# Up-projection start-up: two low-half splits of the Strassen operands moved from Vector to GpSimd, with the Vector and Scalar orders around them and the hidden-sum steps rearranged

A Trainium2 kernel in raw Bass, reviewed for correctness before it was run.

## The reference

~~~python
import math
import jax
import jax.numpy as jnp
from jax import lax
import numpy as np
D_MODEL = 1024
BATCH = 1
SEQ = 1024
DEPTH = 1
DEC_BATCH = 8
DEC_SEQ = 4
PAST_LEN = 512
PAGE_SIZE = 128
SSM_WIDTH = D_MODEL // 2
SSM_GROUP = 16
N_SSM_GROUPS = SSM_WIDTH // SSM_GROUP
SSM_STATE = 64
N_HEADS = 8
HEAD_DIM = 64
ATTN_WIDTH = N_HEADS * HEAD_DIM
N_IDX_HEADS = 8
IDX_DIM = 64
TOPK_MAX = 256
Q_BLOCK = 128
N_BUCKETS = 32
MAX_DISTANCE = 128
D_FF = 4 * D_MODEL
EPS = 1e-6
IN_SPLITS = (SSM_WIDTH, ATTN_WIDTH, ATTN_WIDTH, ATTN_WIDTH, N_IDX_HEADS * IDX_DIM, IDX_DIM, N_IDX_HEADS, D_MODEL, D_MODEL)
D_IN = SSM_WIDTH + 3 * ATTN_WIDTH + N_IDX_HEADS * IDX_DIM + IDX_DIM + N_IDX_HEADS + 2 * D_MODEL
kernel_name = 'hybrid_s5_dsa_gated_decode_step'
def _split_offsets():
    offs, acc = [], 0
    for w in IN_SPLITS[:-1]:
        acc += w
        offs.append(acc)
    return offs
def rms_norm(x, g):
    xf = x.astype(jnp.float32)
    y = xf * lax.rsqrt(jnp.mean(xf * xf, axis=-1, keepdims=True) + EPS)
    return (y * g.astype(jnp.float32)).astype(x.dtype)
def project_inputs(x, norm1_g, w_in, q_norm_g, k_norm_g):
    B, T, _ = x.shape
    h = rms_norm(x, norm1_g)
    z = jnp.einsum('btd,de->bte', h, w_in)
    u, q, k, v, qi, ki, wi, g_ssm, g_attn = jnp.split(z, _split_offsets(), axis=-1)
    q = rms_norm(q.reshape(B, T, N_HEADS, HEAD_DIM), q_norm_g)
    k = rms_norm(k.reshape(B, T, N_HEADS, HEAD_DIM), k_norm_g)
    v = v.reshape(B, T, N_HEADS, HEAD_DIM)
    qi = qi.reshape(B, T, N_IDX_HEADS, IDX_DIM)
    return u, q, k, v, qi, ki, wi, g_ssm, g_attn
def zoh_discretize(a_re, a_im, log_dt, b_re, b_im):
    f32 = jnp.float32
    a_re = a_re.astype(f32)
    a_im = a_im.astype(f32)
    dt = jnp.exp(log_dt.astype(f32))[:, None]
    mag = jnp.exp(a_re * dt)
    ab_re = mag * jnp.cos(a_im * dt)
    ab_im = mag * jnp.sin(a_im * dt)
    den = a_re * a_re + a_im * a_im
    f_re = ((ab_re - 1.0) * a_re + ab_im * a_im) / den
    f_im = (ab_im * a_re - (ab_re - 1.0) * a_im) / den
    b_re = b_re.astype(f32)
    b_im = b_im.astype(f32)
    bb_re = f_re[..., None] * b_re - f_im[..., None] * b_im
    bb_im = f_re[..., None] * b_im + f_im[..., None] * b_re
    return ab_re, ab_im, bb_re, bb_im
def _ssm_combine(e1, e2):
    ar1, ai1, br1, bi1 = e1
    ar2, ai2, br2, bi2 = e2
    return (ar2 * ar1 - ai2 * ai1,
            ar2 * ai1 + ai2 * ar1,
            ar2 * br1 - ai2 * bi1 + br2,
            ar2 * bi1 + ai2 * br1 + bi2)
def ssm_branch(u, h0_re, h0_im, a_re, a_im, log_dt, b_re, b_im, c_re, c_im, d_skip, w_glu):
    B, T, _ = u.shape
    f32 = jnp.float32
    ab_re, ab_im, bb_re, bb_im = zoh_discretize(a_re, a_im, log_dt, b_re, b_im)
    ug = u.astype(f32).reshape(B, T, N_SSM_GROUPS, SSM_GROUP)
    bu_re = jnp.einsum('btgi,gpi->btgp', ug, bb_re)
    bu_im = jnp.einsum('btgi,gpi->btgp', ug, bb_im)
    h0_re = h0_re.astype(f32)
    h0_im = h0_im.astype(f32)
    bu_re = bu_re.at[:, 0].add(ab_re * h0_re - ab_im * h0_im)
    bu_im = bu_im.at[:, 0].add(ab_re * h0_im + ab_im * h0_re)
    a_r = jnp.broadcast_to(ab_re, bu_re.shape)
    a_i = jnp.broadcast_to(ab_im, bu_im.shape)
    _, _, h_re, h_im = lax.associative_scan(_ssm_combine, (a_r, a_i, bu_re, bu_im), axis=1)
    y = (jnp.einsum('btgp,gip->btgi', h_re, c_re.astype(f32))
         - jnp.einsum('btgp,gip->btgi', h_im, c_im.astype(f32))
         + d_skip.astype(f32).reshape(N_SSM_GROUPS, SSM_GROUP) * ug)
    y = jax.nn.gelu(y.reshape(B, T, SSM_WIDTH))
    y = y * jax.nn.sigmoid(y @ w_glu.astype(f32))
    return y.astype(u.dtype), h_re[:, -1], h_im[:, -1]
def t5_bucket(dist):
    n = jnp.maximum(dist, 0)
    max_exact = N_BUCKETS // 2
    nf = jnp.maximum(n, 1).astype(jnp.float32)
    large = max_exact + (jnp.log(nf / max_exact) / math.log(MAX_DISTANCE / max_exact)
                         * (N_BUCKETS - max_exact)).astype(jnp.int32)
    large = jnp.minimum(large, N_BUCKETS - 1)
    return jnp.where(n < max_exact, n, large)
def indexer_scores(qi, wi, ki):
    s = jax.nn.relu(jnp.einsum('bthd,bsd->bths', qi, ki).astype(jnp.float32) * IDX_DIM ** -0.5)
    return jnp.einsum('bths,bth->bts', s, wi.astype(jnp.float32) * N_IDX_HEADS ** -0.5)
def attend_selected(q, k_sel, v_sel, sel_idx, q_pos, rel_bias):
    dist = q_pos[None, :, None] - sel_idx
    valid = dist >= 0
    bias = rel_bias.astype(jnp.float32)[t5_bucket(dist)]
    logits = jnp.einsum('bthd,btkhd->bthk', q, k_sel).astype(jnp.float32) * HEAD_DIM ** -0.5
    logits = logits + jnp.swapaxes(bias, -1, -2)
    logits = jnp.where(valid[:, :, None, :], logits, -jnp.inf)
    p = jax.nn.softmax(logits, axis=-1)
    return jnp.einsum('bthk,btkhd->bthd', p.astype(v_sel.dtype), v_sel)
def prompt_sparse_attention(q, k, v, qi, wi, ki, rel_bias):
    B, L = q.shape[:2]
    topk = min(TOPK_MAX, L // 4)
    n_blocks = L // Q_BLOCK
    key_pos = jnp.arange(L, dtype=jnp.int32)
    b_ix = jnp.arange(B)[:, None, None]
    def block(bi):
        t0 = bi * Q_BLOCK
        qb = lax.dynamic_slice_in_dim(q, t0, Q_BLOCK, axis=1)
        qib = lax.dynamic_slice_in_dim(qi, t0, Q_BLOCK, axis=1)
        wib = lax.dynamic_slice_in_dim(wi, t0, Q_BLOCK, axis=1)
        q_pos = t0 + jnp.arange(Q_BLOCK, dtype=jnp.int32)
        sc = indexer_scores(qib, wib, ki)
        sc = jnp.where(key_pos[None, None, :] <= q_pos[None, :, None], sc, -jnp.inf)
        _, idx = lax.top_k(sc, topk)
        return attend_selected(qb, k[b_ix, idx], v[b_ix, idx], idx, q_pos, rel_bias)
    out = lax.map(block, jnp.arange(n_blocks, dtype=jnp.int32))
    return jnp.moveaxis(out, 0, 1).reshape(B, L, ATTN_WIDTH)
def sample_sparse_attention(layer, q, k_new, v_new, qi, wi, ki_new, cache_k, cache_v, cache_kidx, page_table, rel_bias):
    DB, T = q.shape[:2]
    n_pages = page_table.shape[1]
    past = n_pages * PAGE_SIZE
    L = past + T
    topk = min(TOPK_MAX, L // 4)
    ki_past = cache_kidx[layer, page_table].reshape(DB, past, IDX_DIM)
    ki_all = jnp.concatenate([ki_past, ki_new.astype(ki_past.dtype)], axis=1)
    q_pos = past + jnp.arange(T, dtype=jnp.int32)
    sc = indexer_scores(qi, wi, ki_all)
    sc = jnp.where(jnp.arange(L, dtype=jnp.int32)[None, None, :] <= q_pos[None, :, None], sc, -jnp.inf)
    _, idx = lax.top_k(sc, topk)
    b_ix = jnp.arange(DB)[:, None, None]
    in_past = (idx < past)[..., None, None]
    pidx = jnp.minimum(idx, past - 1)
    phys = page_table[b_ix, pidx // PAGE_SIZE]
    off = pidx % PAGE_SIZE
    nidx = jnp.clip(idx - past, 0, T - 1)
    k_sel = jnp.where(in_past, cache_k[layer, phys, off], k_new[b_ix, nidx])
    v_sel = jnp.where(in_past, cache_v[layer, phys, off], v_new[b_ix, nidx])
    out = attend_selected(q, k_sel, v_sel, idx, q_pos, rel_bias)
    return out.reshape(DB, T, ATTN_WIDTH)
def merge_and_ffn(x, y_ssm, y_attn, g_ssm, g_attn, w_ssm_out, w_attn_out, w_o, norm2_g, w_up, w_down):
    mix = jax.nn.sigmoid(g_ssm) * (y_ssm @ w_ssm_out) + jax.nn.sigmoid(g_attn) * (y_attn @ w_attn_out)
    x = x + mix @ w_o
    h = rms_norm(x, norm2_g)
    return x + jnp.square(jax.nn.relu(h @ w_up)) @ w_down
def setup_inputs(seed: int = 0) -> dict:
    key = jax.random.key(seed)
    ks = iter(jax.random.split(key, 32))
    f32 = jnp.float32
    n_pages = PAST_LEN // PAGE_SIZE
    n_used = DEC_BATCH * n_pages
    n_phys = (n_used * 5 + 3) // 4
    def nrm(shape, scale):
        return jax.random.normal(next(ks), shape, f32) * scale
    x_prompt = nrm((BATCH, SEQ, D_MODEL), 1.0)
    x_sample = nrm((DEC_BATCH, DEC_SEQ, D_MODEL), 1.0)
    cache_k = nrm((DEPTH, n_phys, PAGE_SIZE, N_HEADS, HEAD_DIM), 1.0)
    cache_v = nrm((DEPTH, n_phys, PAGE_SIZE, N_HEADS, HEAD_DIM), 1.0)
    cache_kidx = nrm((DEPTH, n_phys, PAGE_SIZE, IDX_DIM), 1.0)
    state_ssm_re = nrm((DEPTH, DEC_BATCH, N_SSM_GROUPS, SSM_STATE), 1.0)
    state_ssm_im = nrm((DEPTH, DEC_BATCH, N_SSM_GROUPS, SSM_STATE), 1.0)
    page_table = jax.random.permutation(next(ks), n_phys)[:n_used].reshape(DEC_BATCH, n_pages).astype(jnp.int32)
    rel_bias = nrm((N_BUCKETS, N_HEADS), 0.5)
    norm1_g = 1.0 + nrm((DEPTH, D_MODEL), 0.02)
    w_in = nrm((DEPTH, D_MODEL, D_IN), D_MODEL ** -0.5)
    q_norm_g = 1.0 + nrm((DEPTH, HEAD_DIM), 0.02)
    k_norm_g = 1.0 + nrm((DEPTH, HEAD_DIM), 0.02)
    n_idx = jnp.arange(SSM_STATE, dtype=f32)
    ssm_a_re = -0.5 + nrm((DEPTH, N_SSM_GROUPS, SSM_STATE), 0.01)
    ssm_a_im = jnp.pi * n_idx + nrm((DEPTH, N_SSM_GROUPS, SSM_STATE), 0.01)
    ssm_log_dt = jax.random.uniform(next(ks), (DEPTH, N_SSM_GROUPS), f32, math.log(1e-3), math.log(1e-1))
    ssm_b_re = nrm((DEPTH, N_SSM_GROUPS, SSM_STATE, SSM_GROUP), (2 * SSM_GROUP) ** -0.5)
    ssm_b_im = nrm((DEPTH, N_SSM_GROUPS, SSM_STATE, SSM_GROUP), (2 * SSM_GROUP) ** -0.5)
    ssm_c_re = nrm((DEPTH, N_SSM_GROUPS, SSM_GROUP, SSM_STATE), (2 * SSM_STATE) ** -0.5)
    ssm_c_im = nrm((DEPTH, N_SSM_GROUPS, SSM_GROUP, SSM_STATE), (2 * SSM_STATE) ** -0.5)
    ssm_d = nrm((DEPTH, SSM_WIDTH), 0.5)
    w_glu = nrm((DEPTH, SSM_WIDTH, SSM_WIDTH), SSM_WIDTH ** -0.5)
    w_ssm_out = nrm((DEPTH, SSM_WIDTH, D_MODEL), SSM_WIDTH ** -0.5)
    w_attn_out = nrm((DEPTH, ATTN_WIDTH, D_MODEL), ATTN_WIDTH ** -0.5)
    w_o = nrm((DEPTH, D_MODEL, D_MODEL), D_MODEL ** -0.5)
    norm2_g = 1.0 + nrm((DEPTH, D_MODEL), 0.02)
    w_up = nrm((DEPTH, D_MODEL, D_FF), D_MODEL ** -0.5)
    w_down = nrm((DEPTH, D_FF, D_MODEL), D_FF ** -0.5)
    return {'x_prompt': x_prompt, 'x_sample': x_sample, 'cache_k': cache_k, 'cache_v': cache_v,
            'cache_kidx': cache_kidx, 'state_ssm_re': state_ssm_re, 'state_ssm_im': state_ssm_im,
            'page_table': page_table, 'rel_bias': rel_bias, 'norm1_g': norm1_g, 'w_in': w_in,
            'q_norm_g': q_norm_g, 'k_norm_g': k_norm_g, 'ssm_a_re': ssm_a_re, 'ssm_a_im': ssm_a_im,
            'ssm_log_dt': ssm_log_dt, 'ssm_b_re': ssm_b_re, 'ssm_b_im': ssm_b_im, 'ssm_c_re': ssm_c_re,
            'ssm_c_im': ssm_c_im, 'ssm_d': ssm_d, 'w_glu': w_glu, 'w_ssm_out': w_ssm_out,
            'w_attn_out': w_attn_out, 'w_o': w_o, 'norm2_g': norm2_g, 'w_up': w_up, 'w_down': w_down}
def reference(x_prompt, x_sample, cache_k, cache_v, cache_kidx, state_ssm_re, state_ssm_im, page_table,
              rel_bias, norm1_g, w_in, q_norm_g, k_norm_g, ssm_a_re, ssm_a_im, ssm_log_dt, ssm_b_re, ssm_b_im,
              ssm_c_re, ssm_c_im, ssm_d, w_glu, w_ssm_out, w_attn_out, w_o, norm2_g, w_up, w_down):
    xp, xs = x_prompt, x_sample
    B = xp.shape[0]
    kp_l, vp_l, kip_l, srp_l, sip_l = [], [], [], [], []
    ks_l, vs_l, kis_l, srs_l, sis_l = [], [], [], [], []
    for layer in range(DEPTH):
        ssm_params = (ssm_a_re[layer], ssm_a_im[layer], ssm_log_dt[layer], ssm_b_re[layer], ssm_b_im[layer],
                      ssm_c_re[layer], ssm_c_im[layer], ssm_d[layer], w_glu[layer])
        out_params = (w_ssm_out[layer], w_attn_out[layer], w_o[layer], norm2_g[layer], w_up[layer], w_down[layer])
        u, q, k, v, qi, ki, wi, g_s, g_a = project_inputs(xp, norm1_g[layer], w_in[layer], q_norm_g[layer], k_norm_g[layer])
        h0 = jnp.zeros((B, N_SSM_GROUPS, SSM_STATE), jnp.float32)
        y_s, h_re, h_im = ssm_branch(u, h0, h0, *ssm_params)
        y_a = prompt_sparse_attention(q, k, v, qi, wi, ki, rel_bias)
        xp = merge_and_ffn(xp, y_s, y_a, g_s, g_a, *out_params)
        kp_l.append(k)
        vp_l.append(v)
        kip_l.append(ki)
        srp_l.append(h_re)
        sip_l.append(h_im)
        u, q, k, v, qi, ki, wi, g_s, g_a = project_inputs(xs, norm1_g[layer], w_in[layer], q_norm_g[layer], k_norm_g[layer])
        y_s, h_re, h_im = ssm_branch(u, state_ssm_re[layer], state_ssm_im[layer], *ssm_params)
        y_a = sample_sparse_attention(layer, q, k, v, qi, wi, ki, cache_k, cache_v, cache_kidx, page_table, rel_bias)
        xs = merge_and_ffn(xs, y_s, y_a, g_s, g_a, *out_params)
        ks_l.append(k)
        vs_l.append(v)
        kis_l.append(ki)
        srs_l.append(h_re)
        sis_l.append(h_im)
    return (xp, xs,
            jnp.stack(kp_l), jnp.stack(vp_l), jnp.stack(kip_l), jnp.stack(srp_l), jnp.stack(sip_l),
            jnp.stack(ks_l), jnp.stack(vs_l), jnp.stack(kis_l), jnp.stack(srs_l), jnp.stack(sis_l))
_drawn_inputs = setup_inputs
def setup_inputs(seed=0):
    import zlib
    import numpy as np
    out = dict(_drawn_inputs(seed))
    spreads = {}
    factors = {'norm1_g': 2.82, 'q_norm_g': 8.0, 'k_norm_g': 3.131, 'ssm_a_re': 4.026, 'norm2_g': 3.116}
    for name, (base, spread) in spreads.items():
        noise = np.random.default_rng([zlib.crc32(name.encode()), seed]).standard_normal(out[name].shape)
        drawn = base * np.exp(spread * noise) if base else spread * noise
        out[name] = jnp.asarray(drawn.astype(out[name].dtype))
    for name, factor in factors.items():
        out[name] = (out[name] * factor).astype(out[name].dtype)
    return out
~~~

## The kernel before

This version passed the check below.

Parts that the change does not touch are left out, as marked.

~~~python
import math
from contextlib import ExitStack
import numpy as np
import concourse.bass as bass
from concourse import mybir
P = 128
D = 1024
KD = D // P
SEQ = 1024
NB, NS = 8, 4
T = SEQ + NB * NS
NT = SEQ // P + 1
H, HD = 8, 64
AW = H * HD
G, GI, SP_ = 32, 16, 64
GP = G // 2
L = 8
NC = SEQ // L
UC = NC + 1 + 2 * NB
YC = NC + 1 + NB
SC = UC + 1
PAST, PAGE = 512, 128
NPG = PAST // PAGE
LS = PAST + NS
FF = 4 * D
EPS = 1e-6
TOPK, TOPKS = 256, LS // 4
NBUCK = 32
OFF_U, OFF_Q, OFF_K, OFF_V, OFF_QI, OFF_KI, OFF_G = 0, 512, 1024, 1536, 2048, 2560, 2632
TH = T // 3
NEG = 1e38
HIDE = 1e30
FIRST = TOPK // P
TWOPI = 2 * math.pi
# ... lines 35 to 37 left out
MAGIC = 1.5 * 2 ** 23
PICLAMP = 3.1415925
ARENA_AT = 16512
WORDS = 53200
# ... lines 42 to 45 left out
ALU = mybir.AluOpType
ACT = mybir.ActivationFunctionType
AX = mybir.AxisListType
# ... lines 49 to 66 left out
def hybrid_kernel(nc, a, outs):
    (y_prompt, y_sample, nk_p, nv_p, nki_p, sre_p, sim_p, nk_s, nv_s, nki_s, sre_s, sim_s) = outs
    ctx = ExitStack()
    psum = ctx.enter_context(nc.psum_tensor("psum", [P, 8, 512], F32))
    def sem(name):
        return nc.alloc_semaphore(name=name)
# ... lines 73 to 99 left out
    def scratch(name, shape):
        return nc.dram_tensor(name, shape, F32, kind="Internal").ap()
# ... lines 102 to 125 left out
    WC = 256
# ... lines 127 to 130 left out
    S = view(31896, 2, GP, SC)
    Uc = view(36568, G, UC)
    BT = view(41208, GP, 2, 2, SP_)
    w_in = a["w_in"].rearrange("l (k p) e -> p (l k) e", p=P)
    CHUNKS = [(OFF_U, WC), (OFF_U + WC, WC), (OFF_KI, P), (OFF_QI, WC), (OFF_QI + WC, WC), (OFF_V, WC), (OFF_V + WC, WC)]
# ... lines 136 to 156 left out
    NX = 8
# ... lines 158 to 160 left out
    SD = 4
    scaled = view(27288, SD, 4, P)
    uTm = view(41208, 4, L, UC)
    BA = view(45860, 2, GP, L, GI)
# ... lines 165 to 184 left out
    VSETS = [(h, g0, min(3, GP - g0)) for g0 in range(0, GP, 3) for h in range(2)]
# ... lines 186 to 190 left out
    SC_AT = 45860
# ... lines 192 to 197 left out
    SC_WORDS = at + LS
# ... lines 199 to 203 left out
    BG = 4
    NG = NB // BG
    HR = H * NS
    qiT = view(36568, 4, T)
    PB = [g * BG + s for s in range(BG) for g in range(NG)]
# ... lines 209 to 215 left out
    R = view(50600, 2, SEQ)
# ... lines 217 to 229 left out
    UNITS = [(i, h) for i in range(FIRST, NT - 1) for h in range(H)]
    PAIRS = len(UNITS) // 2 + 1
    SAMPLE = PAIRS - 2
    V_STEPS = [(n, k) for n in range(1, NT) for k in range(KD)]
    V_OF_PAIR = []
    for pair in range(PAIRS):
        take = (3, 3, 2)[pair % 3] if pair < 21 else (2, 2, 0, 4)[pair - 21]
        V_OF_PAIR.append(V_STEPS[:take])
        V_STEPS = V_STEPS[take:]
    assert not V_STEPS
    UC_EARLY = 2 * T // UC
    SUMS = 2 * ((2 * SAMPLE + 1) % 3)
    PAGE_OF_PAIR = {3 + 2 * n: n for n in range(NB)}
    def ring_of(p):
        return p if p < 2 * SAMPLE else p + 2
    UU = [(0, 0), (1, 0), (0, 1), (1, 1), (2, 0), (3, 0), (0, 2), (1, 2), (2, 1), (3, 1), (2, 2), (3, 2)]
    U_OF_W0 = 8
    PARS = 14
    with nc.Block() as block:
# ... lines 249 to 303 left out
        def _(sp):
            def load_x(i):
                src = a["x_prompt"][0, i * P:(i + 1) * P, :] if i < NT - 1 else \
                    a["x_sample"].rearrange("b t d -> (b t) d")
                sp.dma_start(xt[i % NX][0:tw(i), :], src).then_inc(x_in[i % NX], 16)
            load_x(0)
            load_x(1)
# ... lines 311 to 966 left out
    M = view(40952, G, P)
# ... lines 968 to 990 left out
    WIDE = NT - 3
    wide_masks = view(50600 + sc_off[WIDE] // 2, (keys_of(WIDE) + keys_of(WIDE + 1)) // 2)
    NTK = NT - FIRST
# ... lines 994 to 1002 left out
    ONE_ULP = 2.0 ** -24 * (1 + 2.0 ** -12)
    ACT_TILES = (3, 6, 7)
    ALONE = 3
# ... lines 1006 to 1022 left out
    GJ = [(c, m, t3) for c in range(8) for m in range(2) for t3 in range(3)]
    QJ = [(which, c, i) for which in range(2) for c in range(2) for i in range(NT)]
    LJ = [(m, t3) for t3 in range(3) for m in range(4)]
    VA = 3
# ... lines 1027 to 1033 left out
    BANKS = 6
    SCAN_AT = 11
    def k_stores(n, slot):
        return len([m for m in range(2 * NT, n) if m % 3 == slot])
    with nc.Block() as block:
# ... lines 1039 to 1136 left out
        def _(pool):
            tt = nc.gpsimd.tensor_tensor
            chain = [0]
            def link(ins):
# ... lines 1141 to 1150 left out
            for r, (x, y, op) in enumerate(((start[0], start[1], ALU.subtract), (start[1], start[0], ALU.add))):
                link(tt(t1, a4[0], x, ALU.mult))
                link(tt(t2, a4[1], y, ALU.mult))
                link(tt(t1, t1, t2, op))
                link(tt(ends[:, r].rearrange("p b g -> p g b"), t1, late[r], ALU.add))
            link(pool.memset(turn[:, 0, :, 0:1], 1.0))
            link(pool.memset(turn[:, 1, :, 0:1], 0.0))
            for k in range(7):
# ... lines 1159 to 1167 left out
                t1, t2 = (x[:, 0:GP * n].rearrange("p (g c) -> p g c", c=n) for x in turn_t)
                link(tt(t1, fr, er, ALU.mult))
                link(tt(t2, fi, ei, ALU.mult))
                link(tt(turn[:, 0, :, lo + 1:2 * lo], t1, t2, ALU.subtract))
                link(tt(t1, fr, ei, ALU.mult))
                link(tt(t2, fi, er, ALU.mult))
                link(tt(turn[:, 1, :, lo + 1:2 * lo], t1, t2, ALU.add))
            pool.memset(mark, 0.0).then_inc(turned, 1)
            for n in range(9, 13):
# ... lines 1177 to 1181 left out
            for z in range(2):
                pool.wait_ge(wg_hi_done, z + 1)
                tt(wglu_lo[:, 2 * z:2 * z + 2], wglu[:, 2 * z:2 * z + 2], f32(wglu_hi[z]), ALU.subtract).then_inc(wg_lo_done, 1)
            pool.wait_ge(y2_hi_done, 1)
            tt(y2_lo[0], y2[:, :, 0:TH], f32(y2_hi[0]), ALU.subtract).then_inc(y2_lo0_done, 1)
        @block.scalar
        def _(act):
# ... lines 1189 to 1555 left out
    PAIRS = [(i, m) for i in range(NT - 1) for m in range(4)]
    NPAIR = len(PAIRS)
    WIDE_ROWS = 4
    U_WIDE = 4 * WIDE_ROWS
    ON_ACT, ON_DVE = 0, 1
# ... lines 1561 to 1894 left out
    TURNS = (0, 1, 5)
# ... lines 1896 to 2148 left out
    WQ = 256
# ... lines 2150 to 2157 left out
    XAHEAD = 5
# ... lines 2159 to 2163 left out
    MJ = [(m, t3) for m in range(KD) for t3 in range(3)]
# ... lines 2165 to 2247 left out
    TQ, TF = T // 4, T // 2
# ... lines 2249 to 2254 left out
    PJ = [(0, q) for q in range(4)] + [(1, q) for q in range(4)] + [(2, 0), (2, 1), (3, 0), (3, 1), (2, 2), (3, 2), (2, 3), (3, 3)]
    OJ = [(c, q, z) for c, q in PJ for z in range(2)]
    RESID = {0: 1, 1: 2, 3: 3, 4: 4, 5: 5, 6: 6, 7: 7, 8: 8, 9: 9, 10: 10, 11: 11}
    XG = NT // 3 * P
    x1_dram = scratch("x1_dram", [P, KD, T])
    B11, B21, B22, T2, T1, T3, T4 = range(7)
    A11, A12, A22, S1, S2, S3, S4 = range(7)
    X, Y, Z, W = range(4)
    PROD = {1: (A11, B11, X), 2: (A12, B21, X), 3: (S4, B22, W), 4: (A22, T4, Z),
            5: (S1, T1, W), 6: (S2, T2, Y), 7: (S3, T3, Z)}
    FIRSTS = (1, 5, 6, 7)
    KH = KD // 2
    B_AT = (10648, 14872, 19096, 23320, 27544, 31768, 35992)
    bh = [view_r(f"b_hi{j}", at, KH, TF) for j, at in enumerate(B_AT)]
    bl = [view_r(f"b_lo{j}", at + KH * TF, KH, TF) for j, at in enumerate(B_AT)]
    t2raw = view(B_AT[T4] + KH * TF, KH, TF)
    halves = (slice(0, TQ), slice(TQ, TF))
    def h2(r, s):
        return xT[:, KH * r:KH * (r + 1), TF * s:TF * (s + 1)]
    FC = 256
    NCH = FF // FC
    NE = 5
    EJ = [(0, 1), (1, 1), (0, 2), (1, 2), (2, 1), (3, 1), (2, 2), (4, 1), (3, 2), (4, 2)]
    UJ = list(EJ)
    for c_ in range(NCH):
        UJ += [(c_, p_) for p_ in ((6, 7, 5, 4, 3) if c_ < NE else (1, 6, 7, 5, 2, 4, 3))]
    NU = len(UJ)
    RING = 6
    E_AT = (48152, 40792, 51224, 41816, 42840, 35992, 43864, 20120, 37016, 21144)
    R_AT = (40792, 41816, 42840, 43864, 8472, 9496)
# ... lines 2285 to 2296 left out
    LAST_SQ = [added_before(max(n for n, j in enumerate(OJ) if j[1] == q) + 1) for q in range(4)]
    def at_u(c, p):
        return UJ.index((c, p))
    HI_ORDER = (0, 2, 1, 3, 4, 6, 5, 7, 8, 9)
    DVE_LOW = (1, 3, 4, 6, 5, 7, 8, 9, 10, 11, 12, 13, 14)
# ... lines 2302 to 2320 left out
    def p1_of(c):
        return p1s[c if c < NE else 0]
    def pair(b):
        return psum[:, 2 * b:2 * b + 2, 0:TQ]
    def two(x):
        return x.rearrange("p (u t) -> p u t", u=2)
    FD = 2 * FC
    ND_ = FF // FD
    EH = D // 2
    DP = (1, 2, 6, 7, 4, 5, 3)
    DJ = [(d, p) for d in range(ND_) for p in DP]
    ND = len(DJ)
    SLOTS = 5
    S_AT = (31768, 27544, 14872, 35992, 19096)
# ... lines 2335 to 2342 left out
    CA = {X: view(10648, 4, TF), Y: view(12760, 4, TF), W: view(2200, 4, TF), Z: view(4312, 4, TF)}
# ... lines 2344 to 2348 left out
    BLOCKS = ((CA[X], 0, 0), (CA[Z], 1, 0), (c22, 1, 1), (CA[W], 0, 1))
    Y_DVE = (16, 18)
    CUTS = [(P * i, min(P, TF - P * i)) for i in range(5)]
# ... lines 2352 to 2366 left out
    with nc.Block() as block:
# ... lines 2368 to 2379 left out
        dve_chain = sem("s9_dve_chain")
        b_hi = [sem(f"s9_b_hi{j}") for j in range(7)]
        b_lo = [sem(f"s9_b_lo{j}") for j in range(7)]
        t_sum = [sem(f"s9_t_sum{j}") for j in range(4)]
        raw_e_in = [sem(f"s9_raw_e{c}") for c in range(NE)]
        raw_u_in = [sem("s9_raw_u0"), sem("s9_raw_u1")]
        su_done = sem("s9_su")
# ... lines 2387 to 2423 left out
        U_END = len(UJ)
        LASTC = NCH - 1
        @block.sync
        def _(sp):
# ... lines 2428 to 2446 left out
            def load_raw_b(n):
                d, p = DJ[n]
                j = PROD[p][1]
                count = 2 * d + 2 - (NE if j == B11 else 0)
                if count > 0:
                    sp.wait_ge(h_st[j], 16 * count)
# ... lines 2453 to 2498 left out
            store_e(4)
            sp.wait_ge(b_lo[T1], 1)
            load_u(1)
            sp.wait_ge(e_st, 16 * NE)
            for c in range(NCH):
                if c < NE:
                    if c:
                        sp.wait_ge(ts_done, 4 * (c - 1) + 1)
                    else:
                        sp.wait_ge(b_lo[T4], 1)
                        sp.wait_ge(b_lo[B22], 1)
                    sp.dma_start(C11s, hid_dram[c, B11]).then_inc(b11_in, 16)
                if c:
                    for j, buf in ((T1, T1s), (T2, T2s), (T3, T3s), (T4, T4s)):
                        sp.wait_ge(ts_done, 4 * (c - 1) + (T1, T2, T3, T4).index(j) + 1)
                        store_h(c - 1, j, buf)
                if c == NE + 2:
                    sp.wait_ge(u2_done, NE)
                    load_raw_b(0)
                    load_raw_b(1)
# ... lines 2519 to 2526 left out
                sp.wait_ge(h22, c + 1)
                store_h(c, B22, C22s)
                if c >= NE:
                    sp.wait_ge(h11, c + 1)
                    store_h(c, B11, C11s)
                sp.wait_ge(h21, c + 1)
                store_h(c, B21, C21s)
            for n in (3, 4):
                sp.wait_ge(db_lo, n - 2)
                load_raw_b(n)
            for j, buf in ((T1, T1s), (T2, T2s), (T3, T3s), (T4, T4s)):
                sp.wait_ge(ts_done, 4 * LASTC + (T1, T2, T3, T4).index(j) + 1)
                store_h(LASTC, j, buf)
            for n in range(5, ND):
# ... lines 2541 to 2571 left out
        def _(pe):
# ... lines 2573 to 2603 left out
            def up(n):
# ... lines 2605 to 2608 left out
                low_done(pe, n)
                pe.wait_ge(b_lo[j], 1)
                if n < len(EJ):
                    if p == 1 and c < 2:
# ... lines 2613 to 2634 left out
                for u in range(2):
                    for k in range(KH):
                        cols = slice(TQ * u, TQ * (u + 1))
                        last = split_mm(psum[:, 2 * b + u, 0:TQ], (s[0][:, k, :], s[1][:, k, :]),
                                        (bh[j][:, k, cols], bl[j][:, k, cols]),
                                        p in FIRSTS and k == 0, k == KH - 1, p not in FIRSTS)
                last.then_inc(up_mm, 1)
# ... lines 2642 to 2723 left out
        def _(act):
# ... lines 2725 to 2743 left out
            def split_wo(c):
# ... lines 2745 to 2747 left out
                for z in range(2):
                    nc.scalar.activation(woh[c % 2][:, wo_half(z)], wo[:, wo_half(z)], ACT.Copy).then_inc(wo_hi_done, 1)
            def high_b(j, src, cols=slice(0, TF)):
                nc.scalar.activation(bh[j][:, :, cols], src[:, :, cols], ACT.Copy).then_inc(b_hi[j], 1)
            def high_u(n):
                c, p = UJ[n]
# ... lines 2754 to 2758 left out
                else:
# ... lines 2760 to 2766 left out
                    elif m < RING:
                        act.wait_ge(b_lo[T4], 1)
                        act.wait_ge(b_lo[B22], 1)
                    else:
                        act.wait_ge(up_mm, n - RING + 1)
# ... lines 2772 to 2778 left out
            def copy_p1(n):
# ... lines 2780 to 2783 left out
                if c == 4:
                    act.wait_ge(scaled_q, 4)
                if c == NE:
                    act.wait_ge(u2_done, 1)
                elif c > NE:
                    act.wait_ge(u2_done, c)
                nc.scalar.activation(two(p1_of(c)), pair(c if c < 4 else X), ACT.Copy).then_inc(p1_done, 1)
            def square_11(n):
                c, _ = UJ[n]
                act.wait_ge(up_mm, n + 1)
                if c < NE:
                    if c:
                        act.wait_ge(e_st, 16 * c)
                    relu_square(0 if c == 4 else c, b11e, h11)
                else:
                    act.wait_ge(ts_done, 4 * (c - 1) + 1)
                    if c > NE:
                        act.wait_ge(h_st[B11], 16 * (c - NE))
                    relu_square(X, C11s, h11)
            def square_22(c):
                act.wait_ge(c22_done, c + 1)
                if c:
                    act.wait_ge(ts_done, 4 * (c - 1) + 3)
                    act.wait_ge(h_st[B22], 16 * c)
                else:
                    act.wait_ge(b_lo[T4], 1)
                relu_square(Y, C22s, h22)
            def square_21(c):
# ... lines 2812 to 2832 left out
                elif i != A22:
                    act.wait_ge(raw_d_in[i], 16 * (d + 1))
                nc.scalar.activation(dah[n % SLOTS], src_d(n), ACT.Copy).then_inc(da_hi, 1)
            def take_y(n):
                b, i = divmod(n, 5)
                bank = 4 + i % 4 if b == 2 else i
                act.wait_ge(yT_done, n + 1)
                if n >= 8:
                    act.wait_ge(y_st[n % 8], 16 * stored(n, n % 8))
                w = CUTS[i][1]
                nc.scalar.activation(yout[0:w, n % 8, :], psum[0:w, bank, :], ACT.Copy).then_inc(y_done, 1)
            mixing_scalar(act)
            act.wait_ge(m8_mm, len(MJ))
            residual(0)
            for i in range(16):
                if i in RESID:
                    residual(RESID[i])
                square(2 * i)
                if i == 11:
                    root(0)
                if i == 14:
                    root(2)
                square(2 * i + 1)
                if i == 12:
                    root(1)
                if i == 0:
                    split_wo(1)
                if i == 4:
                    split_wo(2)
                if i == 8:
                    split_wo(3)
                if i == 11:
                    high_u(0)
                    high_u(2)
                if i == 13:
                    act.wait_ge(scaled_q, 2)
                    high_b(B11, h2(0, 0))
                if i == 14:
                    high_b(B21, h2(1, 0))
                    high_u(1)
            high_u(3)
            copy_p1(0)
            high_u(4)
            high_u(6)
            copy_p1(1)
            root(3)
            high_u(5)
            square_11(2)
            act.wait_ge(t_sum[1], 1)
            high_b(T2, t2raw, halves[0])
            high_b(T1, h2(0, 0), halves[0])
            high_u(7)
            square_11(3)
            high_u(8)
            high_u(9)
            copy_p1(4)
            act.wait_ge(t_sum[1], 2)
            high_b(T2, t2raw, halves[1])
            copy_p1(5)
            high_b(T1, h2(0, 0), halves[1])
            square_11(6)
            high_u(10)
            copy_p1(7)
            act.wait_ge(t_sum[2], 1)
            high_b(T3, h2(0, 1))
            high_u(11)
            square_11(8)
            act.wait_ge(t_sum[3], 1)
            high_b(T4, h2(1, 0))
            square_11(9)
            high_u(12)
            act.wait_ge(up_mm, len(EJ))
            high_b(B22, h2(1, 1))
            high_u(13)
            high_u(14)
            high_u(15)
            for n in range(len(EJ), NU):
                c, p = UJ[n]
                if p == 1:
                    copy_p1(n)
                if p == 5:
                    square_22(c)
                if p == 2:
                    square_11(n)
                    if c == LASTC:
                        high_d(0)
                        high_d(1)
                if p == 4:
                    square_21(c)
                if p == 3:
                    square_12(c)
                if n + RING < NU:
                    high_u(n + RING)
            for n in range(2, ND):
                high_d(n)
            for n in range(20):
                if n not in Y_DVE:
                    take_y(n)
        @block.gpsimd
        def _(pool):
            tt = nc.gpsimd.tensor_tensor
            def add_square(n):
                c, q, z = OJ[n]
                pool.wait_ge(sq_done, n + 1)
                if c == 0 and z == 0:
                    return
                if added_before(n):
                    pool.wait_ge(acc_done, added_before(n))
                tt(acc[:, q, :], acc[:, q, :], sqr[:, added_before(n) % 2, :], ALU.add).then_inc(acc_done, 1)
            def split_wo(c):
                for z in range(2):
                    pool.wait_ge(wo_hi_done, 2 * c + z + 1)
                    tt(wol[c % 2][:, wo_half(z)], wo[:, wo_half(z)], f32(woh[c % 2][:, wo_half(z)]),
                       ALU.subtract).then_inc(wo_lo_done, 1)
            def low_u(n):
                pool.wait_ge(ua_hi, high_count(n))
                tt(slot_u(n)[1], src_u(n), f32(slot_u(n)[0]), ALU.subtract).then_inc(ua_lo, 1)
            def low_d(n):
                pool.wait_ge(da_hi, n + 1)
                tt(dal[n % SLOTS], src_d(n), f32(dah[n % SLOTS]), ALU.subtract).then_inc(da_lo, 1)
            def sums_d(d, which):
                raw = raw_d[d % 2]
                w11, w12 = raw[:, 0::2, 0:EH], raw[:, 1::2, 0:EH]
                w21, w22 = raw[:, 0::2, EH:D], raw[:, 1::2, EH:D]
                if which == 1:
                    for j in (2, 3):
                        pool.wait_ge(raw_d_in[j], 16 * (d + 1))
                    tt(s_d[0], w21, w22, ALU.add).then_inc(sd_done, 1)
                    pool.wait_ge(sd_done, 4 * d + 1)
                    pool.wait_ge(raw_d_in[0], 16 * (d + 1))
                    tt(s_d[1], s_d[0], w11, ALU.subtract).then_inc(sd_done, 1)
                if which == 3:
                    if d:
                        pool.wait_ge(da_lo, 7 * d)
                    tt(s_d[2], w11, w21, ALU.subtract).then_inc(sd_done, 1)
                if which == 4:
                    pool.wait_ge(da_lo, 7 * d + 4)
                    tt(s_d[3], w12, s_d[1], ALU.subtract).then_inc(sd_done, 1)
            mixing_gpsimd(pool)
            pool.memset(ones, 1.0).then_inc(ones_set, 1)
            for i in range(16):
                add_square(2 * i)
                add_square(2 * i + 1)
                if i == 0:
                    split_wo(1)
                if i == 4:
                    split_wo(2)
                if i == 8:
                    split_wo(3)
                if i == 11:
                    low_u(0)
                    low_u(2)
            for n in range(15, NU):
                low_u(n)
            for d in range(ND_):
                low_d(7 * d)
                low_d(7 * d + 1)
                sums_d(d, 1)
                low_d(7 * d + 2)
                sums_d(d, 3)
                low_d(7 * d + 3)
                low_d(7 * d + 4)
                low_d(7 * d + 5)
                sums_d(d, 4)
                low_d(7 * d + 6)
            for mt in range(4):
                pool.wait_ge(drained, 4 * (ND - 5) + mt + 1)
                tt(CA[Z][:, mt, :], CA[Z][:, mt, :], U2a[:, mt, :], ALU.add).then_inc(z_added, 1)
        @block.vector
        def _(dve):
            v = nc.vector
            chain = [0]
            def link(ins):
                chain[0] += 1
                ins.then_inc(dve_chain, 1)
                dve.wait_ge(dve_chain, chain[0])
            def add(n):
                c, q, z = OJ[n]
                dve.wait_ge(mm_done, n + 1)
                dve.wait_ge(T_ev, 3 * c + (0, 1, 2, 2)[q] + 1)
                x = xT[:, 2 * c + z, TQ * q:TQ * (q + 1)]
                v.tensor_tensor(x, psum[:, n % 4, 0:TQ], x, ALU.add).then_inc(x1_done, 1)
            def mean(q):
                dve.wait_ge(sum_done, q + 1)
                x = rs[:, TQ * q:TQ * (q + 1)]
                link(v.tensor_scalar(x, psum[:, 6 + q % 2, 0:TQ], 1.0 / D, EPS, ALU.mult, ALU.add))
                v.reciprocal(x, x).then_inc(mean_done, 1)
            def scale(q, part=range(KD)):
                dve.wait_ge(root_done, q + 1)
                dve.wait_ge(x1_st[q], 16 * KD)
                for m in part:
                    x = xT[:, m, TQ * q:TQ * (q + 1)]
                    ins = v.scalar_tensor_tensor(x, x, g2c[:, m:m + 1], rs[:, TQ * q:TQ * (q + 1)], ALU.mult, ALU.mult)
                if KD - 1 in part:
                    ins.then_inc(scaled_q, 1)
            def low_b(j, src):
                dve.wait_ge(b_hi[j], 2 if j in (T1, T2) else 1)
                v.tensor_tensor(bl[j], src, f32(bh[j]), ALU.subtract).then_inc(b_lo[j], 1)
            def sums_b(u):
                cols = halves[u]
                b11, b12, b22 = h2(0, 0)[:, :, cols], h2(0, 1)[:, :, cols], h2(1, 1)[:, :, cols]
                v.tensor_tensor(b11, b12, b11, ALU.subtract).then_inc(t_sum[0], 1)
                dve.wait_ge(t_sum[0], u + 1)
                v.tensor_tensor(t2raw[:, :, cols], b22, b11, ALU.subtract).then_inc(t_sum[1], 1)
            def low_u(n):
                dve.wait_ge(ua_hi, high_count(n))
                v.tensor_tensor(slot_u(n)[1], src_u(n), f32(slot_u(n)[0]), ALU.subtract).then_inc(ua_lo_dve, 1)
            def sums_u(c, which):
                raw = raw_u[c % 2]
                w11, w12 = raw[:, 0:KH, 0:P], raw[:, KH:KD, 0:P]
                w21, w22 = raw[:, 0:KH, P:FC], raw[:, KH:KD, P:FC]
                if which == 1:
                    dve.wait_ge(raw_u_in[c % 2], 16 * (c // 2 + 1))
                    if c:
                        low_done(dve, at_u(c - 1, 5))
                    else:
                        dve.wait_ge(up_mm, 3)
                    v.tensor_tensor(s_u[0], w21, w22, ALU.add).then_inc(su_done, 1)
                    dve.wait_ge(su_done, 4 * c + 1)
                    if c:
                        low_done(dve, at_u(c - 1, 6))
                    v.tensor_tensor(s_u[1], s_u[0], w11, ALU.subtract).then_inc(su_done, 1)
                if which == 3:
                    if c:
                        low_done(dve, at_u(c - 1, 7))
                    v.tensor_tensor(s_u[2], w11, w21, ALU.subtract).then_inc(su_done, 1)
                if which == 4:
                    if c:
                        low_done(dve, at_u(c - 1, 3))
                    dve.wait_ge(su_done, 4 * c + 2)
                    v.tensor_tensor(s_u[3], w12, s_u[1], ALU.subtract).then_inc(su_done, 1)
            def sum_y(c):
                dve.wait_ge(up_mm, at_u(c, 6) + 1)
                dve.wait_ge(p1_done, c + 1)
                if c:
                    dve.wait_ge(c12_done, c)
                v.tensor_tensor(two(u2), pair(Y), two(p1_of(c)), ALU.add).then_inc(u2_done, 1)
            def sum_z(c):
                dve.wait_ge(up_mm, at_u(c, 7) + 1)
                dve.wait_ge(u2_done, c + 1)
                if c:
                    dve.wait_ge(c22_done, c)
                v.tensor_tensor(two(u3), pair(Z), two(u2), ALU.add).then_inc(u3_done, 1)
            def sum_22(c):
                dve.wait_ge(up_mm, at_u(c, 5) + 1)
                dve.wait_ge(u3_done, c + 1)
                v.tensor_tensor(pair(Y), pair(W), two(u3), ALU.add).then_inc(c22_done, 1)
            def sum_21(c):
                dve.wait_ge(up_mm, at_u(c, 4) + 1)
                v.tensor_tensor(pair(Z), pair(Z), two(u2), ALU.add).then_inc(c21_done, 1)
            def sum_12(c):
                dve.wait_ge(up_mm, at_u(c, 3) + 1)
                v.tensor_tensor(pair(W), pair(W), two(u2), ALU.add).then_inc(c12_done, 1)
            def sums_h(c):
                dve.wait_ge(h12, c + 1)
                if c < NE:
                    dve.wait_ge(b11_in, 16 * (c + 1))
                else:
                    dve.wait_ge(h11, c + 1)
                if c:
                    for j in (T1, T2, T3, T4):
                        dve.wait_ge(h_st[j], 16 * c)
                v.tensor_tensor(T1s, C12s, C11s, ALU.subtract).then_inc(ts_done, 1)
                dve.wait_ge(h22, c + 1)
                dve.wait_ge(ts_done, 4 * c + 1)
                v.tensor_tensor(T2s, C22s, T1s, ALU.subtract).then_inc(ts_done, 1)
                v.tensor_tensor(T3s, C22s, C12s, ALU.subtract).then_inc(ts_done, 1)
                dve.wait_ge(h21, c + 1)
                dve.wait_ge(ts_done, 4 * c + 2)
                v.tensor_tensor(T4s, C21s, T2s, ALU.subtract).then_inc(ts_done, 1)
            def low_d(n):
                dve.wait_ge(db_hi, n + 1)
                v.tensor_tensor(dbl[n % SLOTS], raw_b[n % 3], f32(dbh[n % SLOTS]), ALU.subtract).then_inc(db_lo, 1)
            added = [0]
            def add_x1(n):
                d, i = divmod(n, 7)
                if not 1 <= d <= 4 or i not in X1_AT[d - 1]:
                    return
                mt = X1_AT[d - 1].index(i)
                x = BLOCKS[d - 1][0][:, mt, :]
                dve.wait_ge(x1_in, 16 * d)
                dve.wait_ge(drained, 4 * n)
                v.tensor_tensor(x, x, x1b[:, mt, :], ALU.add).then_inc(x1_added, 1)
                added[0] += 1
            def drain(n, mt):
                d, p = DJ[n]
                to = {1: U2a, 2: CA[X], 6: U2a, 7: c22, 4: CA[Z], 5: c22, 3: CA[W]}[p][:, mt, :]
                dve.wait_ge(dn_mm, 4 * n + mt + 1)
                if d == 0 and p not in (6, 5):
                    v.tensor_copy(two(to), pair(mt)).then_inc(drained, 1)
                    return
                if mt == 0:
                    dve.wait_ge(drained, 4 * (n - 1))
                    if added[0]:
                        dve.wait_ge(x1_added, added[0])
                if n == ND - 3:
                    dve.wait_ge(z_added, mt + 1)
                if n == ND - 2:
                    if mt == 0:
                        dve.wait_ge(u2_added, 8)
                    x = CA[W][:, mt, :]
                    v.tensor_tensor(two(x), pair(mt), two(x), ALU.add).then_inc(last_w, 1)
                if n == ND - 1 and mt == 0:
                    dve.wait_ge(last_w, 4)
                v.tensor_tensor(two(to), pair(mt), two(to), ALU.add).then_inc(drained, 1)
            def add_u2(x, n, mt):
                dve.wait_ge(drained, 4 * n + mt + 1)
                v.tensor_tensor(x[:, mt, :], x[:, mt, :], U2a[:, mt, :], ALU.add).then_inc(u2_added, 1)
            def take_y(n):
                b, i = divmod(n, 5)
                dve.wait_ge(yT_done, n + 1)
                dve.wait_ge(y_st[n % 8], 16 * stored(n, n % 8))
                v.tensor_copy(yout[0:CUTS[i][1], n % 8, :], psum[0:CUTS[i][1], i, :]).then_inc(y_dve, 1)
            mixing_vector(dve)
            for n in range(len(OJ)):
                add(n)
                if n == 22:
                    mean(0)
                if n == 23:
                    scale(0, range(0, 4))
                if n == 24:
                    scale(0, range(4, KD))
                    mean(1)
                if n == 25:
                    scale(1, range(0, 4))
                if n == 26:
                    scale(1, range(4, KD))
                if n == 28:
                    mean(2)
                if n == 29:
                    scale(2)
                if n == 30:
                    low_b(B11, h2(0, 0))
            low_u(1)
            low_b(B21, h2(1, 0))
            mean(3)
            low_u(3)
            dve.wait_ge(scaled_q, 3)
            dve.wait_ge(b_lo[B11], 1)
            sums_b(0)
            low_u(4)
            low_u(6)
            scale(3)
            low_u(5)
            dve.wait_ge(scaled_q, 4)
            sums_b(1)
            low_u(7)
            dve.wait_ge(t_sum[1], 2)
            low_b(T2, t2raw)
            low_u(8)
            low_u(9)
            sums_u(0, 1)
            v.tensor_tensor(h2(0, 1), h2(1, 1), h2(0, 1), ALU.subtract).then_inc(t_sum[2], 1)
            sums_u(0, 3)
            low_u(10)
            dve.wait_ge(b_lo[B21], 1)
            dve.wait_ge(b_lo[T2], 1)
            v.tensor_tensor(h2(1, 0), h2(1, 0), t2raw, ALU.subtract).then_inc(t_sum[3], 1)
            low_b(T3, h2(0, 1))
            low_u(11)
            low_b(T1, h2(0, 0))
            low_u(12)
            sum_y(0)
            dve.wait_ge(t_sum[3], 1)
            low_b(T4, h2(1, 0))
            sum_z(0)
            low_u(13)
            sums_u(0, 4)
            low_b(B22, h2(1, 1))
            low_u(14)
            for n in range(len(EJ), NU):
                c, p = UJ[n]
                if p == 6:
                    if c:
                        sum_y(c)
                    if c + 1 < NCH:
                        sums_u(c + 1, 1)
                if p == (6 if c < NE else 1) and c:
                    sums_h(c - 1)
                if p == 7:
                    if c:
                        sum_z(c)
                    if c + 1 < NCH:
                        sums_u(c + 1, 3)
                if p == 5:
                    sum_22(c)
                    if c + 1 < NCH:
                        sums_u(c + 1, 4)
                if p == 2 and c == LASTC:
                    low_d(0)
                    low_d(1)
                if p == 4:
                    sum_21(c)
                if p == 3:
                    sum_12(c)
            sums_h(LASTC)
            low_d(2)
            for n in range(ND):
                for mt in range(4):
                    drain(n, mt)
                    if mt == 1 and n + 3 < ND:
                        low_d(n + 3)
                    if n == ND - 4:
                        add_u2(c22, n, mt)
                    if n == ND - 3:
                        add_u2(CA[W], n, mt)
                add_x1(n)
            for n in Y_DVE:
                take_y(n)
    ctx.close()
INPUTS = ["x_prompt", "x_sample", "cache_k", "cache_v", "cache_kidx", "state_ssm_re", "state_ssm_im", "page_table",
          "rel_bias", "norm1_g", "w_in", "q_norm_g", "k_norm_g", "ssm_a_re", "ssm_a_im", "ssm_log_dt", "ssm_b_re",
          "ssm_b_im", "ssm_c_re", "ssm_c_im", "ssm_d", "w_glu", "w_ssm_out", "w_attn_out", "w_o", "norm2_g", "w_up",
          "w_down"]
OUTPUTS = [(1, SEQ, D), (NB, NS, D),
           (1, 1, SEQ, H, HD), (1, 1, SEQ, H, HD), (1, 1, SEQ, HD), (1, 1, G, SP_), (1, 1, G, SP_),
           (1, NB, NS, H, HD), (1, NB, NS, H, HD), (1, NB, NS, HD), (1, NB, G, SP_), (1, NB, G, SP_)]
def kernel(**inputs):
    import concourse.bacc as bacc
    from concourse.bass_utils import run_bass_kernel_spmd
    nc = bacc.Bacc("TRN2", target_bir_lowering=False, num_devices=1)
    arrays, aps = {}, {}
    for name in INPUTS:
        arrays[name] = np.ascontiguousarray(inputs[name])
    arrays["bucket_rows"] = bucket_rows()
    for name, x in arrays.items():
        aps[name] = nc.dram_tensor(name, x.shape, mybir.dt.from_np(x.dtype), kind="ExternalInput").ap()
    outs = [nc.dram_tensor(f"out_{i}", shape, F32, kind="ExternalOutput").ap() for i, shape in enumerate(OUTPUTS)]
    hybrid_kernel(nc, aps, outs)
    r = run_bass_kernel_spmd(nc, [arrays], core_ids=[0])
    return tuple(r.results[0][f"out_{i}"] for i in range(len(OUTPUTS)))
~~~

## The change

The change shortens the Vector engine's queue where the second norm hands over to the first up-projection products. The low halves of operands T1 and T4 are computed on GpSimd, which is idle between the squared sums and `low_u(15)`. Vector then issues `low_u(8)`, `low_u(9)`, `sums_u(0, 4)` and `low_b(B22)` earlier, and Scalar runs `square_11(3)` after the second half of T2. For the early chunks `sums_h` is split in two, so that `sum_z` no longer waits behind all four hidden sums.

~~~diff
--- before.py
+++ after.py
@@ -2881,14 +2881,14 @@
             act.wait_ge(t_sum[1], 1)
             high_b(T2, t2raw, halves[0])
             high_b(T1, h2(0, 0), halves[0])
             high_u(7)
-            square_11(3)
             high_u(8)
             high_u(9)
             copy_p1(4)
             act.wait_ge(t_sum[1], 2)
             high_b(T2, t2raw, halves[1])
+            square_11(3)
             copy_p1(5)
             high_b(T1, h2(0, 0), halves[1])
             square_11(6)
             high_u(10)
@@ -2946,8 +2946,11 @@
                        ALU.subtract).then_inc(wo_lo_done, 1)
             def low_u(n):
                 pool.wait_ge(ua_hi, high_count(n))
                 tt(slot_u(n)[1], src_u(n), f32(slot_u(n)[0]), ALU.subtract).then_inc(ua_lo, 1)
+            def low_b(j, src):
+                pool.wait_ge(b_hi[j], 2 if j == T1 else 1)
+                tt(bl[j], src, f32(bh[j]), ALU.subtract).then_inc(b_lo[j], 1)
             def low_d(n):
                 pool.wait_ge(da_hi, n + 1)
                 tt(dal[n % SLOTS], src_d(n), f32(dah[n % SLOTS]), ALU.subtract).then_inc(da_lo, 1)
             def sums_d(d, which):
@@ -2981,8 +2984,10 @@
                     split_wo(3)
                 if i == 11:
                     low_u(0)
                     low_u(2)
+            low_b(T1, h2(0, 0))
+            low_b(T4, h2(1, 0))
             for n in range(15, NU):
                 low_u(n)
             for d in range(ND_):
                 low_d(7 * d)
@@ -3082,9 +3087,14 @@
                 v.tensor_tensor(pair(Z), pair(Z), two(u2), ALU.add).then_inc(c21_done, 1)
             def sum_12(c):
                 dve.wait_ge(up_mm, at_u(c, 3) + 1)
                 v.tensor_tensor(pair(W), pair(W), two(u2), ALU.add).then_inc(c12_done, 1)
-            def sums_h(c):
+            def sums_h(c, parts=(1, 2)):
+                if 1 in parts:
+                    sums_h1(c)
+                if 2 in parts:
+                    sums_h2(c)
+            def sums_h1(c):
                 dve.wait_ge(h12, c + 1)
                 if c < NE:
                     dve.wait_ge(b11_in, 16 * (c + 1))
                 else:
@@ -3095,8 +3105,9 @@
                 v.tensor_tensor(T1s, C12s, C11s, ALU.subtract).then_inc(ts_done, 1)
                 dve.wait_ge(h22, c + 1)
                 dve.wait_ge(ts_done, 4 * c + 1)
                 v.tensor_tensor(T2s, C22s, T1s, ALU.subtract).then_inc(ts_done, 1)
+            def sums_h2(c):
                 v.tensor_tensor(T3s, C22s, C12s, ALU.subtract).then_inc(ts_done, 1)
                 dve.wait_ge(h21, c + 1)
                 dve.wait_ge(ts_done, 4 * c + 2)
                 v.tensor_tensor(T4s, C21s, T2s, ALU.subtract).then_inc(ts_done, 1)
@@ -3176,43 +3187,44 @@
             low_u(5)
             dve.wait_ge(scaled_q, 4)
             sums_b(1)
             low_u(7)
+            low_u(8)
+            low_u(9)
             dve.wait_ge(t_sum[1], 2)
             low_b(T2, t2raw)
-            low_u(8)
-            low_u(9)
             sums_u(0, 1)
             v.tensor_tensor(h2(0, 1), h2(1, 1), h2(0, 1), ALU.subtract).then_inc(t_sum[2], 1)
             sums_u(0, 3)
+            sums_u(0, 4)
             low_u(10)
             dve.wait_ge(b_lo[B21], 1)
             dve.wait_ge(b_lo[T2], 1)
             v.tensor_tensor(h2(1, 0), h2(1, 0), t2raw, ALU.subtract).then_inc(t_sum[3], 1)
             low_b(T3, h2(0, 1))
             low_u(11)
-            low_b(T1, h2(0, 0))
             low_u(12)
             sum_y(0)
-            dve.wait_ge(t_sum[3], 1)
-            low_b(T4, h2(1, 0))
+            low_b(B22, h2(1, 1))
+            low_u(13)
             sum_z(0)
-            low_u(13)
-            sums_u(0, 4)
-            low_b(B22, h2(1, 1))
             low_u(14)
             for n in range(len(EJ), NU):
                 c, p = UJ[n]
                 if p == 6:
                     if c:
                         sum_y(c)
                     if c + 1 < NCH:
                         sums_u(c + 1, 1)
-                if p == (6 if c < NE else 1) and c:
+                if p == 6 and 0 < c < NE:
+                    sums_h1(c - 1)
+                if p == 1:
                     sums_h(c - 1)
                 if p == 7:
                     if c:
                         sum_z(c)
+                    if 0 < c < NE:
+                        sums_h2(c - 1)
                     if c + 1 < NCH:
                         sums_u(c + 1, 3)
                 if p == 5:
                     sum_22(c)
~~~

## The check

The check is the build for the chip, then a run in the instruction-level simulator with its race detector on. The run must end, and the outputs must be finite and agree with the reference within bounds. The ways it can end:

A. it passes
B. a data race: two accesses to the same memory (SBUF, PSUM or DRAM) that nothing orders, a PSUM bank conflict among them
C. a semaphore race: a wait that different increments can meet, or an increment or clear that is not ordered with a wait and can change what the wait sees
D. deadlock or hang: instructions wait on each other for ever, whether the build finds the cycle, the simulator stops, or the run times out
E. NaN or inf turns up in an output or on the way
F. wrong values: finite, but they differ from the reference by more than the check allows
G. a read of memory that was never written or still holds another tile's data, or an access out of bounds
H. the build refuses the kernel: no space, an operand or instruction that the hardware rules do not allow, or a check of the builder such as low-precision accumulation
I. the chip stops the program with an error

## The review, before the run

Several address definitions and parts of the sync queue are not shown, so some aliases are inferred from the constants.

**Arrival of T1 and T4 on GpSimd: safe.** `pool.wait_ge(b_hi[j], 2 if j == T1 else 1)` matches two half-width `high_b(T1, ...)` calls and one `high_b(T4, ...)`. Scalar waits for `t_sum[1]` and `t_sum[3]` before them, so the Vector writes of `h2(0, 0)` and `h2(1, 0)` are ordered.

**`bl[T4]` over `t2raw`: safe.** Both start at `B_AT[T4] + KH * TF`. The last reader of `t2raw` is the `t_sum[3]` subtraction, issued after `b_lo[T2]`. Scalar waits for `t_sum[3]` before `high_b(T4)`, and GpSimd waits for that.

**Consumers on PE: safe.** `pe.wait_ge(b_lo[j], 1)` does not depend on the incrementing engine. Each `b_lo` still gets one increment.

**Ring slots in `xT`: safe.** The slots at 8472 and 9496 are gated by `b_lo[T4]` and `b_lo[B22]`.

**Deadlock: none found.** GpSimd meets `b_hi[T1]` before `b_hi[T4]`, as Scalar produces them. `low_b(B22)` needs `up_mm` 10, and `sum_y(0)` already needs 11. `low_u(14)` needs `high_u(14)`, which needs `b_lo[T4]` from GpSimd and `b_lo[B22]`, issued earlier on Vector. `square_11(3)` still precedes `square_11(6)`, so the `h11` order holds. The relative orders of `high_u` and Vector `low_u` are unchanged.

**`sums_u(0, 4)` earlier: probably safe.** It needs `su_done` 2, met by `sums_u(0, 1)`. The `up_mm` 3 wait there matches reuse of early slots 0 and 2 (48152 and 51224), the likely home of `s_u`.

**`sums_h` split: safe.** For c = 1..4, part 1 runs at p = 6 and part 2 at p = 7, both for c-1. From c = 5 both run at p = 1, and the last chunk has its own call. `ts_done` keeps T1, T2, T3, T4 order, four per chunk. `square_22(c)` waits for `4 * (c - 1) + 3`, and its `c22_done` comes from a later Vector step, so no cycle forms.

**Least trusted: `sp.wait_ge(b_lo[T1], 1)` followed by `load_u(1)`.** The numbers place `raw_u[1]` inside the dead `xT`:
- `xT` spans 2200 to 10648 (8 × 1056 words).
- The two ring slots start at 8472, leaving 6272 words below them.
- That is exactly eight 528-word C/T buffers plus one 2048-word raw buffer.

The gate on T1 places the raw buffer in rows 0 to 3. Each row is 528 words of `h2(0, 0)` followed by 528 of `h2(0, 1)`, so a contiguous 2048-word buffer must cover both.

`h2(0, 1)` is read by `low_b(T3, h2(0, 1))` on Vector. Before the change Vector ran `low_b(T3)`, `low_u(11)`, `low_b(T1)`, so `b_lo[T1]` also meant that T3's read was over. Now `b_lo[T1]` comes from GpSimd, which waits only for Scalar's `b_hi[T1]`.

No other visible edge restores the order. `store_e(4)` should wait for `square_11(9)`. Scalar reaches that after `t_sum[3]`, which Vector issues before `low_b(T3)`. PE waits for `b_lo[T3]` only at product 11, whereas `square_11(9)` needs product 9. The DMA into `raw_u[1]` is therefore unordered against Vector's read of `h2(0, 1)`. Timing may hide the damage, but a race detector would not need wrong data. A hidden `b_lo[T3]` wait or another address would close this.

**Second doubt.** `bl[T1]` (29656 to 31768) is now written without order after Vector's `low_u(8)` and `low_u(9)`. If the hidden `raw_e` buffers lie there, that is another race.

**Numerics: unchanged.** The operations are the same subtractions on float32 data.

Chances: A 25%, B 66%, C 2%, D 3%, E 1%, F 2%, G 0.5%, H 0.3%, I 0.2%.

Forecast: B

## The result

The version failed with a data race.

~~~text
RaceCondition: Single-core race (core 0)
WRITE(view186_at2200_11315) without proper synchronization with prior op READ(view174_at2200_11265) which is DVE instruction #1224, but this WRITE is only synchronized with DVE instructions through #1223. The current op is SDMA packets on HWDGE queue of SP (qSPDynamicHW) engines 0,1,2,3,4,5,6,7,8,9,10,11,12,13,14,15 (#504 on engine 0).
Prior Instruction I-22084 : DVE TensorTensor wait:S[s9_b_hi5]>=1 out=[dt.float32r@b_lo5_11282_set:[[2112, 128], [1, 2112]]] in=[dt.float32@view174_at2200_11265_set+528:[[8448, 128], [1056, 4], [1, 528]], dt.float32@b_hi5_11275_set:[[2112, 128], [1, 2112]]] op=AluOpType.subtract  update:S[s9_b_lo5]++1
Current Instruction I-11556 :  SP DMACopy wait:S[s9_b_lo4]>=1 out=[dt.float32@view186_at2200_11315_set:[[2048, 128], [256, 8], [1, 256]]] in=[dt.float32@w_up_set+256:[[4096, 128], [524288, 8], [1, 256]]] queue=qSPDynamicHW mode=Copy oob_is_err=True cce_op=AluOpType.bypass single_packet=False ant_dge_precooked=True  update:S[s9_raw_u1]+=16
~~~

## The repair

A later version passed the same check. Against the failing version:

~~~diff
--- before.py
+++ after.py
@@ -2492,18 +2492,19 @@
             low_done(sp, 6)
             low_done(sp, 3)
             load_u(0)
             store_e(0)
             store_e(1)
             store_e(2)
             store_e(3)
             store_e(4)
             sp.wait_ge(b_lo[T1], 1)
+            sp.wait_ge(b_lo[T3], 1)
             load_u(1)
             sp.wait_ge(e_st, 16 * NE)
             for c in range(NCH):
                 if c < NE:
                     if c:
                         sp.wait_ge(ts_done, 4 * (c - 1) + 1)
                     else:
                         sp.wait_ge(b_lo[T4], 1)
                         sp.wait_ge(b_lo[B22], 1)
~~~

## Why

The race is on operand memory inside `xT` that the second raw weight load reuses. The semaphore that guards the reuse, `b_lo[T1]`, came to cover less once its producer moved to GpSimd.

**What the message names.** The constants `B11, B21, B22, T2, T1, T3, T4 = range(7)` make `s9_b_lo4` the T1 semaphore and `s9_b_lo5` the T3 semaphore.
- The prior read waits on `s9_b_hi5` and increments `s9_b_lo5`, so it is Vector's `low_b(T3, h2(0, 1))`. Its input is the view at 2200, offset 528, four rows of 528 words with step 1056.
- The write goes to `view186_at2200`, 8 × 256 words per partition. It waits on `s9_b_lo4` and increments `s9_raw_u1`, so it is `load_u(1)`.

**The overlap.** The write covers words 2200 to 4248. Row 0 of `h2(0, 1)` is 2728 to 3256 and lies wholly inside. Row 1 is 3784 to 4312, and its first 464 words lie inside.

**What ordered them before.** Vector issued `low_b(T3, h2(0, 1))`, `low_u(11)` and then `low_b(T1, h2(0, 0))`. By the Trainium skill's PSUM page the VectorE queue is strict FIFO. `sp.wait_ge(b_lo[T1], 1)` therefore covered the T3 read too, although it does not name T3.

**What broke.** The change deletes Vector's `low_b(T1, ...)` and adds it to GpSimd. There it waits only for two increments of `b_hi[T1]`. Scalar issues both before `high_b(T3, h2(0, 1))`, on which the Vector read itself waits. `b_lo[T1]` can therefore reach 1 while Vector has not begun `low_b(T3)`.

The tool says that the write is ordered with Vector only through #1223, one before the read. In Vector's code the instruction before the read is the `t_sum[3]` subtraction. That edge plausibly reaches SP through `store_e(4)` and Scalar, which waits for `t_sum[3]` before `square_11(9)`. The body of `store_e` is left out, so this path is an inference.

**The repair.** One line, `sp.wait_ge(b_lo[T3], 1)`, now stands before `load_u(1)`. `b_lo[T3]` is incremented by the very instruction that reads `h2(0, 1)`, and only once, so the DMA is issued after that read is complete. Scalar's `high_b(T3)` read is covered as well, because `low_b(T3)` waits for `b_hi[T3]`.

This is a cure and does not merely silence the check: it adds the missing edge. The older wait on `b_lo[T1]` must stay, since it covers GpSimd's read of `h2(0, 0)`, which `b_lo[T3]` does not. The repaired version ran to its end, so no cycle arose; `low_b(T3)` precedes the Vector step that needs the second raw buffer.

**What has no part in it.** The repaired version passed with everything else in the change kept: `low_b(T4)` on GpSimd, the later `square_11(3)`, the earlier `low_u(8)`, `low_u(9)`, `sums_u(0, 4)`, `low_b(B22)` and `low_u(13)`, and the split of `sums_h`.

**Not settled.** The run stopped at the ordering error. It does not show whether the DMA would have overtaken the read in time, nor what the added wait costs.

## On a chip

It could do harm: the engines and the DMA run independently, and the Trainium skill's page "The Big Picture" calls unsynchronised access to the same memory a real hazard. If the DMA landed first, `low_b(T3)` would, in the overlapped words, subtract the high half from `w_up` words and give wrong low halves for T3. Whether timing on a chip would ever allow this is shown by nothing above.

## The review in hindsight

The forecast was right, and it named the pair of accesses that the tool reported. The deciding step was to ask what `b_lo[T1]` had implied besides its own operand: "Before the change Vector ran `low_b(T3)`, `low_u(11)`, `low_b(T1)`, so `b_lo[T1]` also meant that T3's read was over."

Its placement of `raw_u[1]` from the constants was also borne out, since the tool gives address 2200 and 2048 words. Its trace through `square_11(9)` to `t_sum[3]` agrees with the tool's "only synchronized with DVE instructions through #1223". The line it said would close the gap, a `b_lo[T3]` wait, is the repair.

The second doubt, that `bl[T1]` might race with the sources of `low_u(8)` and `low_u(9)`, did not come true. The repaired version keeps that placement and passed.

## What to carry to other kernels

When an instruction that increments a semaphore moves to another engine, find every waiter on that semaphore and list what the old engine's queue had finished before the increment. Any of those reads or writes that the waiter relied on, and that no other path still orders, needs its own wait now, even if no line names it. Where a DMA reuses memory, compare its whole address range with every earlier operand there, because one contiguous buffer can cover interleaved halves guarded by different semaphores.
